# A change to a kernel

A Trainium2 kernel in Tile for eight cores. Each change is traced through the code before it is run; then its result is given, and at the end why.

## The inputs

From the reference program:

~~~python
D_MODEL = 1024
BATCH = 1
SEQ = 2048
DEPTH = 1
CTX_LEN = 256
GRID_W = 64
ROPE_THETA = 10000.0
Q_BLOCK = 128
LN_EPS = 1e-5
RMS_EPS = 1e-6
SUBLN_EPS = 1e-5
MLA_HEADS = 8
MLA_NOPE = 64
MLA_ROPE = 32
MLA_V = 64
MLA_Q_LORA = 384
MLA_KV_LORA = 256
MLA_WIDTH = MLA_HEADS * MLA_V
MLA_SCALE = (MLA_NOPE + MLA_ROPE) ** -0.5
DIFF_HEADS = 4
DIFF_HD = 64
DIFF_WIDTH = DIFF_HEADS * 2 * DIFF_HD
DIFF_SCALE = DIFF_HD ** -0.5
IN_SPLITS = (
    MLA_Q_LORA,
    MLA_KV_LORA,
    MLA_ROPE,
    MLA_WIDTH,
    DIFF_WIDTH,
    DIFF_WIDTH,
    DIFF_WIDTH,
    DIFF_WIDTH,
    2 * D_MODEL,
)
N_IN = sum(IN_SPLITS)
IN_OFFSETS = tuple(int(o) for o in np.cumsum(IN_SPLITS)[:-1])
ALPHA = (2 * DEPTH) ** 0.25
BETA = (8 * DEPTH) ** -0.25
kernel_name = "hybrid_mla_diffattn_dit_layer"
_drawn_inputs = setup_float32
def setup_float32(seed: int = 0) -> dict:
    key = jax.random.key(0)
    ks = jax.random.split(key, 20)
    nrm = lambda k, shape, s: jax.random.normal(k, shape, jnp.float32) * s
    L, D = DEPTH, D_MODEL
    return {
        "x": nrm(ks[0], (BATCH, SEQ, D), 1.0),
        "c": nrm(ks[1], (BATCH, D), 1.0),
        "ctx": nrm(ks[2], (BATCH, CTX_LEN, D), 1.0),
        "c_ctx": nrm(ks[3], (D,), 1.0),
        "w_mod": nrm(ks[4], (L, D, 3 * D), 0.5 * D ** -0.5),
        "b_mod": nrm(ks[5], (L, 3 * D), 0.01),
        "w_in": nrm(ks[6], (L, D, N_IN), D ** -0.5),
        "mla_q_norm": 1.0 + nrm(ks[7], (L, MLA_Q_LORA), 0.01),
        "mla_kv_norm": 1.0 + nrm(ks[8], (L, MLA_KV_LORA), 0.01),
        "w_uq": nrm(ks[9], (L, MLA_Q_LORA, MLA_HEADS * (MLA_NOPE + MLA_ROPE)), MLA_Q_LORA ** -0.5),
        "w_ukv": nrm(ks[10], (L, MLA_KV_LORA, MLA_HEADS * (MLA_NOPE + MLA_V)), MLA_KV_LORA ** -0.5),
        "diff_lambda": nrm(ks[11], (L, 4, DIFF_HD), 0.1),
        "diff_subln": 1.0 + nrm(ks[12], (L, 2 * DIFF_HD), 0.01),
        "w_oa": nrm(ks[13], (L, MLA_WIDTH, D), BETA * MLA_WIDTH ** -0.5),
        "w_ob": nrm(ks[14], (L, DIFF_WIDTH, D), BETA * DIFF_WIDTH ** -0.5),
        "w_out": nrm(ks[15], (L, D, D), BETA * D ** -0.5),
        "ln_g": 1.0 + nrm(ks[16], (L, D), 0.01),
        "ln_b": nrm(ks[17], (L, D), 0.01),
    }
def setup_float32(seed=0):
    import zlib
    import numpy as np
    out = dict(_drawn_inputs(seed))
    spreads = {}
    factors = {'ctx': 8.0,
     'c_ctx': 8.0,
     'b_mod': 8.0,
     'mla_q_norm': 8.0,
     'mla_kv_norm': 8.0,
     'w_uq': 8.0,
     'w_ukv': 6.794,
     'diff_lambda': 8.0,
     'diff_subln': 64.0,
     'w_oa': 6.748,
     'ln_g': 31.871,
     'ln_b': 32.84,
     'w_ob': 3.148}
    for name, (base, spread) in spreads.items():
        noise = np.random.default_rng([zlib.crc32(name.encode()), seed]).standard_normal(out[name].shape)
        drawn = base * np.exp(spread * noise) if base else spread * noise
        out[name] = __import__('jax').numpy.asarray(drawn.astype(out[name].dtype))
    for name, factor in factors.items():
        out[name] = (out[name] * factor).astype(out[name].dtype)
    return out
def setup_inputs():
    return {k: jnp.asarray(v).astype(jnp.bfloat16) for k, v in setup_float32(0).items()}
~~~

## The kernel

This version passes the check below. Parts that the changes do not touch are left out, as marked.

~~~python
import numpy as np
from contextlib import ExitStack
from concourse import mybir
import concourse.bass as bass
from concourse.kernels.custom_comms.mesh import tile_mesh_allgather_device, tile_mesh_alltoall_device
F32 = mybir.dt.float32
R32 = mybir.dt.float32r
BF = mybir.dt.bfloat16
ACT = mybir.ActivationFunctionType
ALU = mybir.AluOpType
AX = mybir.AxisListType
ALL = ("core_a", "core_b", "hbm")
GROUPS = [list(range(8))]
MLA_SCALE = 96.0 ** -0.5
DIFF_SCALE = 64.0 ** -0.5
ALPHA = 2.0 ** 0.25
def input_shard_spec():
    return {
        "x": (None, ALL, None),
        "w_mod": (None, None, ALL),
        "b_mod": (None, ALL),
    }
def _rope_rows(d_dim, half, tok):
    inv = 10000.0 ** (-np.arange(half, dtype=np.float64) / half)
    pos = [tok // 64, tok % 64]
    ang = np.zeros((d_dim, len(tok)))
    for d in range(d_dim):
        ang[d] = pos[d // (2 * half)] * inv[d % half]
    return np.cos(ang), np.sin(ang)
def _rope_perm(d_dim, half):
    p = np.zeros((d_dim, d_dim))
    for d in range(d_dim):
        if d % (2 * half) < half:
            p[d + half, d] = -1.0
        else:
            p[d - half, d] = 1.0
    return p
def kernel(tc, ins, outs):
# ... lines 39 to 43 left out
    for r in range(8):
# ... lines 45 to 47 left out
        td.append(np.tile(np.stack([cd, sd], 1)[:, :, None, :], (2, 1, 2, 1)))
        tq.append(np.tile(np.stack([cq_, sq_], 1), (4, 1, 1)))
# ... lines 50 to 57 left out
    E = mybir.EngineType
    with ExitStack() as st:
        per = st.enter_context(tc.sbuf_pool(name="per", bufs=1, side="left"))
        wgp = st.enter_context(tc.sbuf_pool(name="wgp", bufs=3, side="left"))
        wk = st.enter_context(tc.sbuf_pool(name="wk", bufs=2, side="left"))
        PE_ = tc.sbuf_pool(name="pe", bufs=1, side="right")
        pe = PE_.__enter__()
        WS = tc.sbuf_pool(name="wsm", bufs=3, side="right")
        wsm = WS.__enter__()
        PA = tc.sbuf_pool(name="pa", bufs=1, side="right")
        pa_ = PA.__enter__()
        PG = tc.psum_pool(name="psg0", bufs=8)
        psg0 = PG.__enter__()
        gen_pool = [psg0]
        st.enter_context(tc.manual_schedule(engines={E.PE, E.DVE, E.Activation, E.Pool, E.SP}))
        U = lambda f, *a: (lambda: f(*a))
        def gen(shape, dtype=F32, name="g"):
            return gen_pool[0].tile(shape, dtype, name=name, tag="g")
        def wtile(n, name="wg"):
            return wgp.tile([128, 8, n], BF, name=name, tag="wg")
        def stile(shape, name):
            return wsm.tile(shape, BF, name=name, tag="ws")
        def hold(t, src):
            nc.vector.tensor_copy(t, src)
        cin = per.tile([128, 2, 8], BF, name="cin")
        nc.sync.dma_start(out=cin[:, 0, :], in_=ins["c"][0].rearrange("(p k) -> p k", k=8))
        nc.sync.dma_start(out=cin[:, 1, :], in_=ins["c_ctx"].rearrange("(p k) -> p k", k=8))
        bm = per.tile([1, 384], BF, name="bm")
        nc.sync.dma_start(out=bm[:], in_=ins["b_mod"][0:1, :])
        wm = stile([128, 8, 384], "wm")
        nc.sync.dma_start(out=wm[:], in_=ins["w_mod"][0].rearrange("(p k) n -> p k n", k=8))
        xo = per.tile([128, 2, 1024], BF, name="xo")
        nc.sync.dma_start(out=xo[:], in_=ins["x"][0].rearrange("(i p) d -> p i d", p=128))
        cstb = per.tile([128, 3, 128], BF, name="cstb")
        nc.sync.dma_start(out=cstb[:], in_=cst_d[:, :, :])
        idb, prd = cstb[:, 0, :], cstb[:, 1, :]
        co = pa_.tile([128, 2, 1024], BF, name="co")
        nc.sync.dma_start(out=co[:], in_=ins["ctx"][0].rearrange("(i p) d -> p i d", p=128))
        QTd = per.tile([128, 2048], BF, name="QTd")
        KTd = per.tile([128, 2304], BF, name="KTd")
        Vd = per.tile([128, 18, 129], BF, name="Vd")
        QT = per.tile([97, 2048], R32, name="QT")
        KT = per.tile([97, 2304], R32, name="KT")
        Vm = per.tile([128, 18, 65], BF, name="Vm")
        onf = pe.tile([128, 256], F32, name="onf")
        nc.gpsimd.memset(onf[:], 1.0)
        one4 = per.tile([1, 2, 2], BF, name="one4")
        nc.vector.memset(one4[:], 0.0)
        nc.vector.memset(one4[:, :, 0:1], 1.0)
        onesb = per.tile([128, 128], BF, name="onesb")
        nc.vector.memset(onesb[:], 1.0)
        nc.vector.memset(Vd[:, 0:2, 128:129], 1.0)
        nc.vector.memset(Vm[:, 0:2, 64:65], 1.0)
        nc.vector.memset(QTd[64:128, :], 0.0)
        ones = pe.tile([128, 2], R32, name="ones")
        nc.vector.tensor_copy(ones[:], onf[:, 0:2])
        th = per.tile([128, 2, 8], F32, name="th")
        nc.scalar.activation(th[:], cin[:], ACT.Tanh, scale=0.5)
        s2 = per.tile([128, 2, 8], F32, name="s2")
        nc.vector.scalar_tensor_tensor(s2[:], th[:], 1.0, cin[:], op0=ALU.add, op1=ALU.mult)
        nc.vector.tensor_scalar(s2[:], s2[:], 0.5, None, op0=ALU.mult)
        sc = per.tile([128, 8, 2, 2], BF, name="sc")
        nc.vector.tensor_copy(sc[:, :, :, 0], s2[:].rearrange("p v k -> p k v"))
# ... lines 121 to 129 left out
        m6 = per.tile([128, 3, 2], F32, name="m6")
        nc.vector.tensor_reduce(m6[:], pm[:], axis=AX.X, op=ALU.add)
        mod8 = per.tile([128, 8, 6], F32, name="mod8")
# ... lines 133 to 136 left out
        qnb = pe.tile([128, 5], BF, name="qnb")
        wc1 = stile([128, 8, 288], "wc1")
        wc2 = stile([128, 8, 384], "wc2")
        tabd = pe.tile([128, 2, 2, 256], BF, name="tabd")
        tabq = pe.tile([128, 2, 256], F32, name="tabq")
        wdk, wdq, wdv = wtile(512, "wdk"), wtile(512, "wdq"), wtile(512, "wdv")
        wukv = stile([128, 2, 8, 128], "wukv")
        wukvR = pe.tile([128, 2, 1024], R32, name="wukvR")
        wuqR = pe.tile([128, 3, 768], R32, name="wuqR")
        wcr = pe.tile([128, 2, 128], R32, name="wcr")
# ... lines 147 to 160 left out
        idf = per.tile([128, 128], F32, name="idf")
        nc.vector.tensor_copy(idf[:], idb)
        prq = pe.tile([128, 128], R32, name="prq")
        nc.vector.tensor_copy(prq[:], cstb[:, 2, :])
        xT = pa_.tile([128, 2, 8, 128], BF, name="xT")
        cT = pa_.tile([128, 2, 8, 128], BF, name="cT")
# ... lines 167 to 176 left out
        mod = per.tile([128, 24, 2], F32, name="mod")
        nc.vector.tensor_copy(mod[:].rearrange("p b v -> p (b v)"), mod8[:].rearrange("p r s -> p (r s)"))
        nc.vector.tensor_scalar(mod[:, 8:16, :], mod[:, 8:16, :], 1.0, None, op0=ALU.add)
        wcR = pa_.tile([128, 8, 672], R32, name="wcR")
        hr = pa_.tile([128, 8, 512], R32, name="hr")
        hball = per.tile([128, 8, 512], BF, name="hball")
# ... lines 183 to 189 left out
        craw = pa_.tile([128, 2, 512], F32, name="craw")
# ... lines 191 to 197 left out
        for t in range(2):
            csq = wk.tile([128, 512], R32, name="csq", tag="w1")
# ... lines 200 to 202 left out
        kraw = pa_.tile([128, 256], R32, name="kraw")
# ... lines 204 to 208 left out
        qn = pe.tile([128, 5], F32, name="qn")
        nc.vector.tensor_copy(qn[:], qnb[:])
        cqR = pe.tile([128, 3, 256], R32, name="cqR")
        csqq = []
        for t in range(3):
# ... lines 214 to 216 left out
            csq = wk.tile([128, 256], R32, name="csq", tag=("w2", "w2", "w3")[t])
# ... lines 218 to 228 left out
        ka = pa_.tile([128, 256], F32, name="ka")
        kb = pa_.tile([128, 256], F32, name="kb")
        krs = pe.tile([128, 256], R32, name="krs")
        def rsqrt_steps(dst, src, n, eps, t):
# ... lines 233 to 241 left out
            for _ in range(3):
                steps.append(lambda: v.scalar_tensor_tensor(t[0], dst, -0.5, x, op0=ALU.mult, op1=ALU.mult))
                steps.append(lambda: v.tensor_tensor(t[0], t[0], dst, op=ALU.mult))
                steps.append(lambda: v.scalar_tensor_tensor(dst, t[0], 1.5, dst, op0=ALU.add, op1=ALU.mult))
            return steps
        def rsqrt(*a):
            for f in rsqrt_steps(*a):
                f()
        sK = pe.tile([64, 8, 256], BF, name="sK")
        sQ = pe.tile([64, 8, 256], BF, name="sQ")
        sV = pe.tile([128, 8, 2, 129], BF, name="sV")
        sMV = pe.tile([128, 8, 2, 65], BF, name="sMV")
        nc.gpsimd.memset(sV[:, :, :, 128:129], 1.0)
        nc.gpsimd.memset(sMV[:, :, :, 64:65], 1.0)
        def qk_mm(w, jj):
            pq_ = gen([128, 2, 256])
            for b in range(2):
                j = 2 * jj + b
                for k in range(8):
                    nc.tensor.matmul(pq_[:, b, :], w[:, k, j * 128:(j + 1) * 128], hball[:, k, 256:512], start=(k == 0), stop=(k == 7))
            qk = wk.tile([128, 2, 256], BF, name="qk", tag="w1")
            nc.scalar.copy(qk[:], pq_[:])
            return qk, jj
        def qk_rope(st_, dst, between=()):
            qk, jj = st_
# ... lines 267 to 269 left out
            t1 = wk.tile([128, 2, 256], BF, name="t1", tag="w2")
            nc.vector.tensor_tensor(t1[:], qk[:], tabd[:, 0], op=ALU.mult)
            between[0]()
            t2 = wk.tile([128, 2, 256], BF, name="t2", tag="w3")
# ... lines 274 to 282 left out
        rc6 = pe.tile([128, 3, 6], F32, name="rc6")
# ... lines 284 to 293 left out
        for i in range(6):
            dg = pa_.tile([128, 128], F32, name=f"dgr{i}")
            nc.vector.tensor_scalar(dg[:], idf[:], rc6[:, 2, i:i + 1], None, op0=ALU.mult)
            dgs.append(dg)
        def v_mm(t):
            pv = gen([128, 4, 128])
            for k in range(8):
                nc.tensor.matmul(pv[:].rearrange("p a b -> p (a b)"), hball[:, k, 256 + t * 128:384 + t * 128], wdv[:, k, :], start=(k == 0), stop=(k == 7))
            nc.scalar.copy(sV[:, 0::2, t, 0:128], pv[:])
            nc.scalar.copy(sV[:, 1::2, t, 0:128], pv[:])
# ... lines 304 to 330 left out
        ckv = pe.tile([128, 2, 512], R32, name="ckv")
        for t in range(2):
            nc.vector.scalar_tensor_tensor(ckv[:, t, :], craw[:, t, :], qn[:, 3 + t:4 + t], rkv[:], op0=ALU.mult, op1=ALU.mult)
        rq = pe.tile([128, 2, 256], F32, name="rq")
# ... lines 335 to 339 left out
        PS = tc.sbuf_pool(name="ps", bufs=1, side="right")
        ps_ = PS.__enter__()
        sMK = ps_.tile([64, 8, 256], R32, name="sMK")
        sMQ = ps_.tile([96, 8, 256], R32, name="sMQ")
        def exchange(pairs):
            with tc.collective(replica_groups=GROUPS, shared_outs=[o for o, _ in pairs], sems=len(pairs)) as cc:
                for (o, i), sem in zip(pairs, cc.sems):
                    if len(i.shape) == 3:
                        cc.remote_dma_broadcast_einops(o, i, remote_sem=sem, rearrange="R p S f -> S p R f")
                    else:
                        cc.remote_dma_broadcast_einops(o, i, remote_sem=sem, repeat="R p f -> S p R f")
                for (o, _), sem in zip(pairs, cc.sems):
                    cc.wait_inc(sem, 16, acquire=[o])
        exchange([(KTd[0:64, 256:2304].rearrange("d (r i) -> d r i", r=8), sK[:]),
                  (QTd[0:64, :].rearrange("d (r i) -> d r i", r=8), sQ[:]),
                  (Vd[:, 2:18, :].rearrange("p (r t) d -> p r (t d)", r=8), sV[:].rearrange("p h t d -> p h (t d)"))])
        for jj in range(2):
# ... lines 357 to 377 left out
        def mla_rope():
            pr_ = gen([128, 2, 256])
            for b in range(2):
                for k in range(3):
                    nc.tensor.matmul(pr_[:, b, :], wuqR[:, k, b * 128:(b + 1) * 128], cqR[:, k, :], start=(k == 0), stop=(k == 2))
            qs = ps_.tile([128, 2, 256], R32, name="qs")
            nc.vector.tensor_tensor(qs[:], pr_[:], rq[:], op=ALU.mult)
            ta = ps_.tile([128, 2, 256], F32, name="ta")
            for b in range(2):
                nc.gpsimd.tensor_tensor(ta[:, b, :], qs[:, b, :], tabq[:, 0, :], op=ALU.mult)
            fs["rope"] = qs, ta
        def mla_nope(jj):
            pn = gen([128, 2, 256])
            for b in range(2):
                j = 2 * jj + b
                for k in range(3):
                    nc.tensor.matmul(pn[:, b, :], wuqR[:, k, 256 + j * 128:384 + j * 128], cqR[:, k, :], start=(k == 0), stop=(k == 2))
            for o in range(2):
                nc.vector.tensor_tensor(sMQ[0:64, 4 * jj + o:4 * jj + o + 3:2, :], pn[64 * o:64 * o + 64], rq[64 * o:64 * o + 64], op=ALU.mult)
        def mla_rope_end():
            qs, ta = fs["rope"]
            prt = gen([128, 2, 256])
            nc.tensor.matmul(prt[:], prq[:], qs[:], start=True, stop=True)
            tb = ps_.tile([128, 2, 256], F32, name="tb")
            for b in range(2):
                nc.vector.tensor_tensor(tb[:, b, :], prt[:, b, :], tabq[:, 1, :], op=ALU.mult)
            for hh in range(4):
                nc.vector.tensor_tensor(sMQ[64:96, hh:hh + 5:4, :], ta[32 * hh:32 * hh + 32], tb[32 * hh:32 * hh + 32], op=ALU.add)
        fs = {}
# ... lines 407 to 415 left out
        scr = per.tile([1, 16], BF, name="scr")
        def after(i, src):
            nc.sync.dma_start(out=scr[0:1, i:i + 1], in_=src)
        def gate_load(b):
            base = (672, 2720, 3232, 3744, 4256, 4768)[b]
            wgs[b] = wtile(512)
            nc.sync.dma_start(out=wgs[b][:], in_=w_in[:, :, base:base + 512])
        after(0, sV[0:1, 7, 1, 0:1])
        gate_load(0)
        PS.__exit__(None, None, None)
        WS.__exit__(None, None, None)
        PE_.__exit__(None, None, None)
        PG.__exit__(None, None, None)
        p2 = st.enter_context(tc.sbuf_pool(name="p2", bufs=1, side="left"))
        pp = st.enter_context(tc.sbuf_pool(name="pp", bufs=3, side="left"))
        pst = st.enter_context(tc.psum_pool(name="pst", bufs=2))
        psa = st.enter_context(tc.psum_pool(name="psa", bufs=2))
        psg = st.enter_context(tc.psum_pool(name="psg", bufs=2))
        gen_pool[0] = psg
        gT = p2.tile([128, 8, 256], BF, name="gT")
        thT = p2.tile([128, 16, 256], BF, name="thT")
        def gate_unit(b, jj):
            box = {}
            def mm(i, k0):
                if "p" not in box:
                    box["p"] = gen([128, 2, 256])
                j = 2 * jj + i
                for k in range(k0, k0 + 4):
                    nc.tensor.matmul(box["p"][:, i, :], wgs[b][:, k, j * 128:(j + 1) * 128], hball[:, k, 256:512], start=(k == 0), stop=(k == 7))
            def end():
                pg, j0 = box["p"], b * 4 + 2 * jj
                if b < 2:
                    tg = wk.tile([128, 2, 256], F32, name="tg", tag="w2")
                    nc.scalar.activation(tg[:], pg[:], ACT.Tanh, scale=0.5)
                    nc.vector.scalar_tensor_tensor(gT[:, j0:j0 + 2, :], tg[:], 1.0, pg[:], op0=ALU.add, op1=ALU.mult)
                else:
                    nc.scalar.activation(thT[:, j0 - 8:j0 - 6, :], pg[:], ACT.Tanh, scale=0.5)
            def last():
                mm(1, 4)
                end()
            return [(0.5, U(mm, 0, 0)), (0.5, U(mm, 0, 4)), (0.5, U(mm, 1, 0)), (0.5, last)]
        fo = st.enter_context(tc.sbuf_pool(name="fo", bufs=1, side="right"))
        woab = fo.tile([128, 8, 1024], BF, name="woab")
        wout = fo.tile([128, 8, 1024], BF, name="wout")
        sub = per.tile([128, 1], F32, name="sub")
        subb = per.tile([128, 1], BF, name="subb")
        nc.sync.dma_start(out=subb[:], in_=ins["diff_subln"][0].rearrange("(p o) -> p o", o=1))
        lng = fo.tile([128, 1024], BF, name="lng")
        lnb = fo.tile([128, 1024], BF, name="lnb")
        nc.sync.dma_start(out=lng[:], in_=ins["ln_g"][0].partition_broadcast(128))
        nc.sync.dma_start(out=lnb[:], in_=ins["ln_b"][0].partition_broadcast(128))
        dl = fo.tile([128, 4, 64], BF, name="dl")
# ... lines 468 to 483 left out
        nlam = per.tile([128, 1], F32, name="nlam")
        gbc = fo.tile([128, 1024], BF, name="gbc")
        def prep_lam():
            nc.vector.tensor_scalar(sub[:], subb[:], 0.5 * (1.0 - (0.8 - 0.6)), None, op0=ALU.mult)
            lp = fo.tile([128, 2, 64], F32, name="lp")
            nc.vector.tensor_tensor(lp[:], dl[:, 0::2, :], dl[:, 1::2, :], op=ALU.mult)
            ls = fo.tile([128, 2], F32, name="ls")
            nc.vector.tensor_reduce(ls[:], lp[:], axis=AX.X, op=ALU.add)
            le = fo.tile([128, 2], F32, name="le")
            nc.scalar.activation(le[:], ls[:], ACT.Exp)
            nc.vector.tensor_tensor(nlam[:], le[:, 1:2], le[:, 0:1], op=ALU.subtract)
            nc.vector.tensor_scalar(nlam[:], nlam[:], -(0.8 - 0.6), None, op0=ALU.add)
        def prep_wob(k):
            nc.vector.tensor_scalar(woab[:, 4 + k, :], woab[:, 4 + k, :], sub[:], None, op0=ALU.mult)
        def prep_gate(h):
            pgb = gen([128, 4, 128])
            for j in range(4):
                dg = wk.tile([128, 128], BF, name="dg")
                nc.vector.tensor_scalar(dg[:], idb, mod[:, 16 + h * 4 + j, 0:1], 0.5, op0=ALU.mult, op1=ALU.mult)
                nc.tensor.matmul(pgb[:, j, :], onesb[:], dg[:], start=True, stop=True)
            nc.vector.tensor_copy(gbc[:, h * 512:(h + 1) * 512], pgb[:].rearrange("p a b -> p (a b)"))
        def prep_wout(k):
            nc.vector.tensor_tensor(wout[:, k, :], wout[:, k, :], gbc[:], op=ALU.mult)
        def chunk(Q, rows, c):
            return Q[0:rows, :].rearrange("d (r p i) -> d p r i", r=8, p=2)[:, c // 2, 4 * (c % 2):4 * (c % 2) + 4, :]
        HD = dict(i=0, Q=QTd, K=KTd, mr=64, sr=128, V=Vd, dv=128, scale=DIFF_SCALE)
        HM = dict(i=1, Q=QT, K=KT, mr=96, sr=97, V=Vm, dv=64, scale=MLA_SCALE)
        nmax = p2.tile([128, 2, 4, 4], F32, name="nmax")
        xmax = p2.tile([128, 2, 5], F32, name="xmax")
        rcp = p2.tile([128, 4], F32, name="rcp")
        def max_piece(H, c, qt, g):
            nm, mx = nmax[:, H["i"], c], xmax[:, qt % 2]
            q0 = (4 * (c % 2) + qt) * 256 + (c // 2) * 128
            n = 512 if g < 4 else 256
            pm_ = gen([128, 512])
            nc.tensor.matmul(pm_[:, 0:n], H["Q"][0:H["mr"], q0:q0 + 128], H["K"][0:H["mr"], g * 512:g * 512 + n], start=True, stop=True)
            nc.vector.tensor_reduce(mx[:, g:g + 1], pm_[:, 0:n], axis=AX.X, op=ALU.max)
            if g == 4:
                nc.vector.tensor_reduce(nm[:, qt:qt + 1], mx, axis=AX.X, op=ALU.max, negate=True)
        def max_full(H, c):
            return [(0.26 if g < 4 else 0.13, U(max_piece, H, c, qt, g)) for qt in range(4) for g in range(5)] + [(0.3, U(max_end, H, c))]
        def max_ctx(H, c, u):
            pm_ = gen([128, 2, 256])
            for i in range(2):
                q0 = (4 * (c % 2) + 2 * u + i) * 256 + (c // 2) * 128
                nc.tensor.matmul(pm_[:, i, :], H["Q"][0:H["mr"], q0:q0 + 128], H["K"][0:H["mr"], 0:256], start=True, stop=True)
            nc.vector.tensor_reduce(nmax[:, H["i"], c, 2 * u:2 * u + 2], pm_[:], axis=AX.X, op=ALU.max, negate=True)
        def max_end(H, c):
            nm = nmax[:, H["i"], c]
            ptm = gen([1, 4, 128])
            for qt in range(4):
                nc.tensor.transpose(ptm[:, qt, :], nm[:, qt:qt + 1], idf[:])
            r = H["mr"]
            nc.vector.tensor_copy(chunk(H["Q"], r + 1, c)[r:r + 1], ptm[:])
        oD = [p2.tile([128, 8, 128], BF, name=f"oD{p}") for p in range(2)]
        oM = [p2.tile([128, 8, 64], BF, name=f"oM{p}") for p in range(2)]
        rD = [p2.tile([128, 8, 128], BF, name=f"rD{p}") for p in range(2)]
        rM = [p2.tile([128, 8, 64], BF, name=f"rM{p}") for p in range(2)]
        def norm_d(p):
            od = fo.tile([128, 4, 128], F32, name="od")
            nc.vector.scalar_tensor_tensor(od[:], rD[p][:, 1::2, :], nlam[:], rD[p][:, 0::2, :], op0=ALU.mult, op1=ALU.add)
            sq = fo.tile([128, 4, 128], F32, name="sq")
            nc.vector.tensor_tensor(sq[:], od[:], od[:], op=ALU.mult)
            ms = fo.tile([128, 4], F32, name="ms")
            nc.vector.tensor_reduce(ms[:], sq[:], axis=AX.X, op=ALU.add)
            mt = fo.tile([128, 3, 4], F32, name="mt")
            rsqrt(mt[:, 2], ms[:], 128.0, 1e-5, (mt[:, 0], mt[:, 1]))
            odn = fo.tile([128, 4, 128], BF, name=f"odn{p}")
# ... lines 552 to 554 left out
        def trans(p, m):
            if m == 0:
                fs["oT", p] = fo.tile([128, 8, 128], BF, name=f"oT{p}")
            oT = fs["oT", p]
            ptt = gen([128, 4, 128], BF)
            lo = 4 - 4 * m
            for t in range(4):
                src = fs["odn", p][:, t, :] if m == 0 else rM[p][:, 2 * t:2 * t + 2, :].rearrange("p a b -> p (a b)")
                nc.tensor.transpose(ptt[:, t, :], src, idb)
            nc.vector.tensor_tensor(oT[:, lo:lo + 4, :], ptt[:], gT[:, lo:lo + 4, p * 128:(p + 1) * 128], op=ALU.mult)
        def branch(p, m, h):
            box = {}
            lo = 4 - 4 * m
            def mm(j):
                if j == 0:
                    box["p"] = gen([128, 4, 128])
                    if (m, h) == (0, 0):
                        fs["ub", p] = fo.tile([128, 8, 128], BF, name=f"ub{p}")
                        fs["uT", p] = fo.tile([128, 8, 128], BF, name=f"uT{p}")
                oT, pa = fs["oT", p], box["p"]
                dc = (h * 4 + j) * 128
                for k in range(4):
                    nc.tensor.matmul(pa[:, j, :], woab[:, lo + k, dc:dc + 128], oT[:, lo + k, :], start=(k == 0), stop=(k == 3))
                if j < 3:
                    return
                ub, uT = fs["ub", p], fs["uT", p]
                hs = slice(h * 4, h * 4 + 4)
                if m == 0:
                    nc.vector.scalar_tensor_tensor(ub[:, hs, :], thT[:, 8 + h * 4:12 + h * 4, p * 128:(p + 1) * 128], 1.0, pa[:], op0=ALU.add, op1=ALU.mult)
                else:
                    ua = fo.tile([128, 4, 128], BF, name="ua")
                    nc.vector.scalar_tensor_tensor(ua[:], thT[:, hs, p * 128:(p + 1) * 128], 1.0, pa[:], op0=ALU.add, op1=ALU.mult)
                    nc.vector.tensor_tensor(uT[:, hs, :], ua[:], ub[:, hs, :], op=ALU.add)
            return [(0.27, U(mm, j)) for j in range(4)]
        og = fo.tile([128, 8, 1024], BF, name="og")
        def zhalf(p, h):
            box = {}
            def mm(j0):
                if j0 == 0:
                    box["p"] = gen([128, 512])
                    if h == 0:
                        fs["z"] = fo.tile([128, 1024], F32, name="z")
                        fs["zs"] = fo.tile([128, 12], F32, name="zs")
                z, zs, uT, pz = fs["z"], fs["zs"], fs["uT", p], box["p"]
                for j in range(j0, j0 + 2):
                    nc.tensor.matmul(pz[:], uT[:, j, :], wout[:, j, h * 512:(h + 1) * 512], start=(j == 0), stop=(j == 7))
                if j0 < 6:
                    return
                zq = fo.tile([128, 512], BF, name="zq")
                hs = slice(h * 512, (h + 1) * 512)
                nc.vector.scalar_tensor_tensor(z[:, hs], xo[:, p, hs], ALPHA, pz[:], op0=ALU.mult, op1=ALU.add, accum_out=zs[:, h:h + 1])
                nc.scalar.activation(zq[:], z[:, hs], ACT.Square, accum_out=zs[:, 2 + h:3 + h])
            return [(0.53, U(mm, j0)) for j0 in (0, 2, 4, 6)]
        def lnorm(p):
            z, zs = fs["z"], fs["zs"]
            nc.vector.tensor_tensor(zs[:, 4:5], zs[:, 0:1], zs[:, 1:2], op=ALU.add)
            nc.vector.tensor_scalar(zs[:, 4:5], zs[:, 4:5], 1.0 / 1024, None, op0=ALU.mult)
            nc.vector.tensor_tensor(zs[:, 5:6], zs[:, 2:3], zs[:, 3:4], op=ALU.add)
            nc.vector.tensor_tensor(zs[:, 6:7], zs[:, 4:5], zs[:, 4:5], op=ALU.mult)
            nc.vector.scalar_tensor_tensor(zs[:, 7:8], zs[:, 5:6], 1.0 / 1024, zs[:, 6:7], op0=ALU.mult, op1=ALU.subtract)
            rsqrt(zs[:, 8:9], zs[:, 7:8], 1.0, 1e-5, (zs[:, 9:10], zs[:, 10:11]))
            zn = fo.tile([128, 1024], BF, name="zn")
            nc.vector.tensor_scalar(zn[:], z[:], zs[:, 4:5], zs[:, 8:9], op0=ALU.subtract, op1=ALU.mult)
            nc.vector.tensor_tensor(zn[:], zn[:], lng[:], op=ALU.mult)
            nc.vector.tensor_tensor(zn[:], zn[:], lnb[:], op=ALU.add)
            tile_mesh_allgather_device(tc, og[:], zn[:], "R p f -> S p R f", replica_groups=GROUPS)
            nc.sync.dma_start(out=out[0].rearrange("(r a i) d -> a i r d", r=8, a=2)[p], in_=og[:])
        chunks = [(HD, c) for c in range(4)] + [(HM, c) for c in range(4)]
        ptr = p2.tile([128, 2, 2, 128], BF, name="ptr")
        okf = p2.tile([128, 4, 4], BF, name="okf")
        groups = [(n, g) for n in range(8) for g in range(9)]
        pts = {}
        pos = {}
        def scores(H, c, g):
            ps = pst.tile([128, 2, 4, 128], F32, name="ps")
            for j in range(2):
                kt = 2 * g + j
                nc.tensor.matmul(ps[:, j], H["K"][0:H["sr"], kt * 128:(kt + 1) * 128], chunk(H["Q"], H["sr"], c), start=True, stop=True)
            pt = pp.tile([128, 2, 4, 128], BF, name="pt")
            nc.scalar.activation(pt[:], ps[:], ACT.Exp, scale=H["scale"])
            return pt
        def accumulate(H, po, pt, g, j):
            per_bank = 4 // len(po)
            kt = 2 * g + j
            for qt in range(4):
                nc.tensor.matmul(po[qt // per_bank][:, qt % per_bank, :], pt[:, j, qt, :], H["V"][:, kt, :],
                                 start=(kt == 0 and qt % per_bank == 0), stop=(kt == 17), skip_group_check=True)
        def finish(H, c, po, qts=range(4), rc=None):
            dv, per_bank = H["dv"], len(qts) // len(po)
            rc = wk.tile([128, 4], F32, name="rc") if rc is None else rc
            for bk in range(len(po)):
                nc.vector.reciprocal(rc[:, bk * per_bank:(bk + 1) * per_bank], po[bk][:, :, dv])
            for i, qt in enumerate(qts):
                o = po[i // per_bank][:, i % per_bank, 0:dv]
                r = 4 * (c % 2) + qt
                if dv == 128:
                    nc.vector.tensor_scalar(oD[c // 2][:, r, :], o, rc[:, i:i + 1], None, op0=ALU.mult)
                else:
                    nc.vector.tensor_scalar(oM[c // 2][:, r, :], o, rc[:, i:i + 1], 0.5, op0=ALU.mult, op1=ALU.mult)
        def s_group(i):
            n, g = groups[i]
            H, c = chunks[n]
            pts[i] = scores(H, c, g)
        def pv_group(i, j):
            n, g = groups[i]
            H, c = chunks[n]
            if g == 0 and j == 0:
                nb = 1 if H["dv"] == 64 else 2
                pos[n] = [psa.tile([128, 4 // nb, H["dv"] + 1], F32, name="po") for _ in range(nb)]
            po = pos[n]
            accumulate(H, po, pts[i], g, j)
            if g == 8 and j == 1:
                finish(H, c, po)
                if n < 4:
                    per_bank = 4 // len(po)
                    for bk in range(len(po)):
                        nc.vector.tensor_scalar(okf[:, n, bk * per_bank:(bk + 1) * per_bank], po[bk][:, :, H["dv"]], 1e30, None, op0=ALU.is_lt)
        flg = {}
        def flag(lo, hi):
            w = (hi - lo) * 4
            pf = gen([1, w])
            nc.tensor.matmul(pf[:], onesb[:, 0:1], okf[:, lo:hi, :].rearrange("p a b -> p (a b)"), start=True, stop=True)
            fs_ = p2.tile([1, 2], F32, name=f"fs{lo}")
            nc.vector.tensor_reduce(fs_[:, 0:1], pf[:], axis=AX.X, op=ALU.add)
            fi = p2.tile([1, 1], mybir.dt.int32, name=f"fi{lo}")
            nc.vector.tensor_scalar(fi[:], fs_[:, 0:1], 128.0 * w - 0.5, None, op0=ALU.is_lt)
            flg[lo] = fi
        def redo(lo, hi):
            v = nc.values_load(flg[lo][0:1, 0:1], min_val=0, max_val=1)
            with tc.If(v > 0):
                for n in range(lo, hi):
# ... lines 686 to 688 left out
                    for hq in range(2):
                        po = gen([128, 2, H["dv"] + 1])
                        for g in range(9):
                            ps = gen([128, 2, 2, 128])
                            for j in range(2):
                                kt = 2 * g + j
                                nc.tensor.matmul(ps[:, j], H["K"][0:H["sr"], kt * 128:(kt + 1) * 128], chunk(H["Q"], H["sr"], c)[:, 2 * hq:2 * hq + 2, :], start=True, stop=True)
                            nc.scalar.activation(ptr[:], ps[:], ACT.Exp, scale=H["scale"])
                            for j in range(2):
                                for i in range(2):
                                    nc.tensor.matmul(po[:, i, :], ptr[:, j, i, :], H["V"][:, 2 * g + j, :],
                                                     start=(g + j + i == 0), stop=(g == 8 and j == 1), skip_group_check=True)
                        finish(H, c, [po], (2 * hq, 2 * hq + 1), rcp)
        def send(o, r):
            tile_mesh_alltoall_device(tc, r[:], o[:], replica_groups=GROUPS)
        def run(pieces):
            for _, f in pieces:
                f()
        def spread_over(pieces, lo, hi, slots):
            total = sum(c for c, _ in pieces) + 1e-9
            at = 0.0
            for c, f in pieces:
                slots[min(hi - 1, lo + int((hi - lo) * at / total))].append(f)
                at += c
        whole = lambda pieces: (sum(c for c, _ in pieces), U(run, pieces))
        Z = lambda f, *a: [(0.0, U(f, *a))]
        S3 = 27
        slots = [[[] for _ in range(S3)] for _ in range(8)]
        every = [slots[n][q] for n in range(8) for q in range(S3)]
        for n in range(3):
            H, c = chunks[n + 1]
            spread_over([(0.3, U(max_ctx, H, c, 0)), (0.3, U(max_ctx, H, c, 1)), (0.3, U(max_end, H, c))], 12, 22, slots[n])
        spread_over([p for c in range(4) for p in max_full(HM, c)], 14, 4 * S3 - 2, every)
        spread_over([whole(gate_unit(b, jj)) for b in range(6) for jj in range(2)], 6, 4 * S3, every)
        spread_over([(1, prep_lam)] + [(1, U(prep_wob, k)) for k in range(4)], 2, 20, slots[4])
        spread_over(Z(flag, 0, 4), 3, 4, slots[4])
        spread_over(Z(redo, 0, 4) + Z(send, oD[0], rD[0]) + Z(send, oD[1], rD[1]), 9, 10, slots[4])
        spread_over([(1, U(prep_gate, 0)), (1, U(prep_gate, 1))] + [(1, U(prep_wout, k)) for k in range(8)], 0, S3, slots[4])
        spread_over(Z(norm_d, 0), 20, 21, slots[4])
        spread_over(Z(norm_d, 1), 3, 4, slots[5])
        spread_over([(0.3, U(trans, 0, 0)), whole(branch(0, 0, 0)), whole(branch(0, 0, 1)), (0.3, U(trans, 1, 0)), whole(branch(1, 0, 0)), whole(branch(1, 0, 1))], 3, S3, slots[5])
        spread_over(Z(send, oM[0], rM[0]), 0, 1, slots[6])
        spread_over([(0.3, U(trans, 0, 1)), whole(branch(0, 1, 0)), whole(branch(0, 1, 1)), whole(zhalf(0, 0)), whole(zhalf(0, 1))] + Z(lnorm, 0), 12, S3, slots[6])
        max_ctx(HD, 0, 0)
        max_ctx(HD, 0, 1)
        max_end(HD, 0)
        s_group(0)
        for i, (n, g) in enumerate(groups):
            if i + 1 < len(groups):
                s_group(i + 1)
            for q in range(3):
                for f in slots[n][3 * g + q]:
                    f()
                if q < 2:
                    pv_group(i, q)
        send(oM[1], rM[1])
        trans(1, 1)
        for h in range(2):
            run(branch(1, 1, h))
        for h in range(2):
            run(zhalf(1, h))
        lnorm(1)
~~~

## The check

Each version is built for the chip and then run in the instruction-level simulator with its race detector on. The run must end, and the outputs must be finite and agree with the reference within bounds. A version can fail by a data race, a semaphore race, a deadlock, NaN or inf, wrong values, a read of memory that it has not written, or a refusal by the build. The simulator fills memory that was never written with NaN and refuses most reads of bytes that still belong to an earlier tile. Tile gives a tile its slot at its first write; tiles of one tag take their slots in the order in which the code first writes them, while other ready work may be reordered; a deadlock over slots is found when the kernel is built.

## Change 1, to the kernel above

~~~diff
--- before.py
+++ after.py
@@ -73,6 +73,8 @@
         U = lambda f, *a: (lambda: f(*a))
         def gen(shape, dtype=F32, name="g"):
             return gen_pool[0].tile(shape, dtype, name=name, tag="g")
+        def aux(shape, dtype=F32, name="x"):
+            return psx.tile(shape, dtype, name=name, tag="x")
         def wtile(n, name="wg"):
             return wgp.tile([128, 8, n], BF, name=name, tag="wg")
         def stile(shape, name):
@@ -107,7 +109,7 @@
         onesb = per.tile([128, 128], BF, name="onesb")
         nc.vector.memset(onesb[:], 1.0)
         nc.vector.memset(Vd[:, 0:2, 128:129], 1.0)
-        nc.vector.memset(Vm[:, 0:2, 64:65], 1.0)
+        nc.vector.memset(Vm[:, 0:2, 64:65], 2.0)
         nc.vector.memset(QTd[64:128, :], 0.0)
         ones = pe.tile([128, 2], R32, name="ones")
         nc.vector.tensor_copy(ones[:], onf[:, 0:2])
@@ -252,7 +254,7 @@
         sV = pe.tile([128, 8, 2, 129], BF, name="sV")
         sMV = pe.tile([128, 8, 2, 65], BF, name="sMV")
         nc.gpsimd.memset(sV[:, :, :, 128:129], 1.0)
-        nc.gpsimd.memset(sMV[:, :, :, 64:65], 1.0)
+        nc.gpsimd.memset(sMV[:, :, :, 64:65], 2.0)
         def qk_mm(w, jj):
             pq_ = gen([128, 2, 256])
             for b in range(2):
@@ -427,8 +429,9 @@
         PE_.__exit__(None, None, None)
         PG.__exit__(None, None, None)
         p2 = st.enter_context(tc.sbuf_pool(name="p2", bufs=1, side="left"))
-        pp = st.enter_context(tc.sbuf_pool(name="pp", bufs=3, side="left"))
-        pst = st.enter_context(tc.psum_pool(name="pst", bufs=2))
+        pp = st.enter_context(tc.sbuf_pool(name="pp", bufs=4, side="left"))
+        pst = st.enter_context(tc.psum_pool(name="pst", bufs=3))
+        psx = st.enter_context(tc.psum_pool(name="psx", bufs=1))
         psa = st.enter_context(tc.psum_pool(name="psa", bufs=2))
         psg = st.enter_context(tc.psum_pool(name="psg", bufs=2))
         gen_pool[0] = psg
@@ -438,7 +441,7 @@
             box = {}
             def mm(i, k0):
                 if "p" not in box:
-                    box["p"] = gen([128, 2, 256])
+                    box["p"] = aux([128, 2, 256])
                 j = 2 * jj + i
                 for k in range(k0, k0 + 4):
                     nc.tensor.matmul(box["p"][:, i, :], wgs[b][:, k, j * 128:(j + 1) * 128], hball[:, k, 256:512], start=(k == 0), stop=(k == 7))
@@ -494,23 +497,23 @@
             nc.vector.tensor_tensor(nlam[:], le[:, 1:2], le[:, 0:1], op=ALU.subtract)
             nc.vector.tensor_scalar(nlam[:], nlam[:], -(0.8 - 0.6), None, op0=ALU.add)
         def prep_wob(k):
-            nc.vector.tensor_scalar(woab[:, 4 + k, :], woab[:, 4 + k, :], sub[:], None, op0=ALU.mult)
+            nc.gpsimd.tensor_scalar(woab[:, 4 + k, :], woab[:, 4 + k, :], sub[:], None, op0=ALU.mult)
         def prep_gate(h):
-            pgb = gen([128, 4, 128])
+            pgb = aux([128, 4, 128])
             for j in range(4):
                 dg = wk.tile([128, 128], BF, name="dg")
-                nc.vector.tensor_scalar(dg[:], idb, mod[:, 16 + h * 4 + j, 0:1], 0.5, op0=ALU.mult, op1=ALU.mult)
+                nc.vector.tensor_scalar(dg[:], idb, mod[:, 16 + h * 4 + j, 0:1], 0.5 / ALPHA, op0=ALU.mult, op1=ALU.mult)
                 nc.tensor.matmul(pgb[:, j, :], onesb[:], dg[:], start=True, stop=True)
             nc.vector.tensor_copy(gbc[:, h * 512:(h + 1) * 512], pgb[:].rearrange("p a b -> p (a b)"))
         def prep_wout(k):
-            nc.vector.tensor_tensor(wout[:, k, :], wout[:, k, :], gbc[:], op=ALU.mult)
+            nc.gpsimd.tensor_tensor(wout[:, k, :], wout[:, k, :], gbc[:], op=ALU.mult)
         def chunk(Q, rows, c):
             return Q[0:rows, :].rearrange("d (r p i) -> d p r i", r=8, p=2)[:, c // 2, 4 * (c % 2):4 * (c % 2) + 4, :]
         HD = dict(i=0, Q=QTd, K=KTd, mr=64, sr=128, V=Vd, dv=128, scale=DIFF_SCALE)
         HM = dict(i=1, Q=QT, K=KT, mr=96, sr=97, V=Vm, dv=64, scale=MLA_SCALE)
         nmax = p2.tile([128, 2, 4, 4], F32, name="nmax")
         xmax = p2.tile([128, 2, 5], F32, name="xmax")
-        rcp = p2.tile([128, 4], F32, name="rcp")
+        rcp = p2.tile([128, 4, 1], F32, name="rcp")
         def max_piece(H, c, qt, g):
             nm, mx = nmax[:, H["i"], c], xmax[:, qt % 2]
             q0 = (4 * (c % 2) + qt) * 256 + (c // 2) * 128
@@ -586,84 +589,84 @@
                     nc.vector.scalar_tensor_tensor(ua[:], thT[:, hs, p * 128:(p + 1) * 128], 1.0, pa[:], op0=ALU.add, op1=ALU.mult)
                     nc.vector.tensor_tensor(uT[:, hs, :], ua[:], ub[:, hs, :], op=ALU.add)
             return [(0.27, U(mm, j)) for j in range(4)]
-        og = fo.tile([128, 8, 1024], BF, name="og")
+        og = fo.tile([128, 2, 8, 512], BF, name="og")
+        st6 = fo.tile([128, 2, 6], F32, name="st6")
+        mv = fo.tile([128, 6], F32, name="mv")
+        epst = fo.tile([128, 1], F32, name="epst")
+        nc.gpsimd.memset(epst[:], 1e-5 / ALPHA ** 2)
+        def zx(p, h):
+            fs["z", h] = gen([128, 512])
+            nc.tensor.matmul(fs["z", h][:], idb, xo[:, p, h * 512:(h + 1) * 512], start=True, stop=False)
         def zhalf(p, h):
-            box = {}
-            def mm(j0):
-                if j0 == 0:
-                    box["p"] = gen([128, 512])
-                    if h == 0:
-                        fs["z"] = fo.tile([128, 1024], F32, name="z")
-                        fs["zs"] = fo.tile([128, 12], F32, name="zs")
-                z, zs, uT, pz = fs["z"], fs["zs"], fs["uT", p], box["p"]
-                for j in range(j0, j0 + 2):
-                    nc.tensor.matmul(pz[:], uT[:, j, :], wout[:, j, h * 512:(h + 1) * 512], start=(j == 0), stop=(j == 7))
-                if j0 < 6:
-                    return
-                zq = fo.tile([128, 512], BF, name="zq")
+            pz = fs["z", h]
+            for j in range(8):
+                nc.tensor.matmul(pz[:], fs["uT", p][:, j, :], wout[:, j, h * 512:(h + 1) * 512], start=False, stop=(j == 7))
+            nc.vector.bn_stats(out=st6[:, h, :], in_=pz[:])
+        def lnorm(p, fast):
+            nc.vector.bn_aggr(out=mv[:, 0:2], in_=st6[:])
+            if fast:
+                nc.scalar.activation(mv[:, 2:3], mv[:, 1:2], ACT.Sqrt, bias=epst[:])
+            else:
+                rsqrt(mv[:, 3:4], mv[:, 1:2], 1.0, 1e-5 / ALPHA ** 2, (mv[:, 4:5], mv[:, 5:6]))
+            t, zn = [], []
+            for h in range(2):
+                t.append(fo.tile([128, 512], F32, name=f"zt{h}"))
+                zn.append(fo.tile([128, 512], BF, name=f"zn{h}"))
                 hs = slice(h * 512, (h + 1) * 512)
-                nc.vector.scalar_tensor_tensor(z[:, hs], xo[:, p, hs], ALPHA, pz[:], op0=ALU.mult, op1=ALU.add, accum_out=zs[:, h:h + 1])
-                nc.scalar.activation(zq[:], z[:, hs], ACT.Square, accum_out=zs[:, 2 + h:3 + h])
-            return [(0.53, U(mm, j0)) for j0 in (0, 2, 4, 6)]
-        def lnorm(p):
-            z, zs = fs["z"], fs["zs"]
-            nc.vector.tensor_tensor(zs[:, 4:5], zs[:, 0:1], zs[:, 1:2], op=ALU.add)
-            nc.vector.tensor_scalar(zs[:, 4:5], zs[:, 4:5], 1.0 / 1024, None, op0=ALU.mult)
-            nc.vector.tensor_tensor(zs[:, 5:6], zs[:, 2:3], zs[:, 3:4], op=ALU.add)
-            nc.vector.tensor_tensor(zs[:, 6:7], zs[:, 4:5], zs[:, 4:5], op=ALU.mult)
-            nc.vector.scalar_tensor_tensor(zs[:, 7:8], zs[:, 5:6], 1.0 / 1024, zs[:, 6:7], op0=ALU.mult, op1=ALU.subtract)
-            rsqrt(zs[:, 8:9], zs[:, 7:8], 1.0, 1e-5, (zs[:, 9:10], zs[:, 10:11]))
-            zn = fo.tile([128, 1024], BF, name="zn")
-            nc.vector.tensor_scalar(zn[:], z[:], zs[:, 4:5], zs[:, 8:9], op0=ALU.subtract, op1=ALU.mult)
-            nc.vector.tensor_tensor(zn[:], zn[:], lng[:], op=ALU.mult)
-            nc.vector.tensor_tensor(zn[:], zn[:], lnb[:], op=ALU.add)
-            tile_mesh_allgather_device(tc, og[:], zn[:], "R p f -> S p R f", replica_groups=GROUPS)
-            nc.sync.dma_start(out=out[0].rearrange("(r a i) d -> a i r d", r=8, a=2)[p], in_=og[:])
+                nc.vector.scalar_tensor_tensor(t[h][:], fs["z", h][:], mv[:, 0:1], lng[:, hs], op0=ALU.subtract, op1=ALU.mult)
+                if fast and h == 0:
+                    nc.vector.reciprocal(mv[:, 3:4], mv[:, 2:3])
+            nc.vector.scalar_tensor_tensor(zn[0][:], t[0][:], mv[:, 3:4], lnb[:, 0:512], op0=ALU.mult, op1=ALU.add)
+            t2 = fo.tile([128, 512], BF, name="zt2")
+            nc.scalar.activation(t2[:], t[1][:], ACT.Copy, scale=mv[:, 3:4])
+            nc.vector.tensor_tensor(zn[1][:], t2[:], lnb[:, 512:1024], op=ALU.add)
+            o4 = out[0].rearrange("(r a i) d -> a i r d", r=8, a=2)[p]
+            with tc.collective(replica_groups=GROUPS, shared_outs=[og[:, h] for h in range(2)], sems=2) as cc:
+                for h in range(2):
+                    cc.remote_dma_broadcast_einops(og[:, h], zn[h][:], remote_sem=cc.sems[h], repeat="R p f -> S p R f")
+                for h in range(2):
+                    cc.wait_inc(cc.sems[h], 16, acquire=[og[:, h]])
+            for h in range(2):
+                nc.sync.dma_start(out=o4[:, :, h * 512:(h + 1) * 512], in_=og[:, h])
         chunks = [(HD, c) for c in range(4)] + [(HM, c) for c in range(4)]
         ptr = p2.tile([128, 2, 2, 128], BF, name="ptr")
         okf = p2.tile([128, 4, 4], BF, name="okf")
-        groups = [(n, g) for n in range(8) for g in range(9)]
+        steps_ = [(n, kt) for n in range(8) for kt in range(18)]
         pts = {}
         pos = {}
-        def scores(H, c, g):
-            ps = pst.tile([128, 2, 4, 128], F32, name="ps")
-            for j in range(2):
-                kt = 2 * g + j
-                nc.tensor.matmul(ps[:, j], H["K"][0:H["sr"], kt * 128:(kt + 1) * 128], chunk(H["Q"], H["sr"], c), start=True, stop=True)
-            pt = pp.tile([128, 2, 4, 128], BF, name="pt")
+        def scores(H, c, kt):
+            ps = pst.tile([128, 4, 128], F32, name="ps")
+            nc.tensor.matmul(ps[:], H["K"][0:H["sr"], kt * 128:(kt + 1) * 128], chunk(H["Q"], H["sr"], c), start=True, stop=True)
+            pt = pp.tile([128, 4, 128], BF, name="pt")
             nc.scalar.activation(pt[:], ps[:], ACT.Exp, scale=H["scale"])
             return pt
-        def accumulate(H, po, pt, g, j):
+        def accumulate(H, po, pt, kt):
             per_bank = 4 // len(po)
-            kt = 2 * g + j
             for qt in range(4):
-                nc.tensor.matmul(po[qt // per_bank][:, qt % per_bank, :], pt[:, j, qt, :], H["V"][:, kt, :],
+                nc.tensor.matmul(po[qt // per_bank][:, qt % per_bank, :], pt[:, qt, :], H["V"][:, kt, :],
                                  start=(kt == 0 and qt % per_bank == 0), stop=(kt == 17), skip_group_check=True)
-        def finish(H, c, po, qts=range(4), rc=None):
-            dv, per_bank = H["dv"], len(qts) // len(po)
-            rc = wk.tile([128, 4], F32, name="rc") if rc is None else rc
+        def finish(H, c, po, q0=0, rc=None):
+            dv, n = H["dv"], po[0].shape[1]
+            rc = wk.tile([128, 4, 1], F32, name="rc") if rc is None else rc
+            o = (oD if dv == 128 else oM)[c // 2]
             for bk in range(len(po)):
-                nc.vector.reciprocal(rc[:, bk * per_bank:(bk + 1) * per_bank], po[bk][:, :, dv])
-            for i, qt in enumerate(qts):
-                o = po[i // per_bank][:, i % per_bank, 0:dv]
-                r = 4 * (c % 2) + qt
-                if dv == 128:
-                    nc.vector.tensor_scalar(oD[c // 2][:, r, :], o, rc[:, i:i + 1], None, op0=ALU.mult)
-                else:
-                    nc.vector.tensor_scalar(oM[c // 2][:, r, :], o, rc[:, i:i + 1], 0.5, op0=ALU.mult, op1=ALU.mult)
-        def s_group(i):
-            n, g = groups[i]
+                nc.vector.reciprocal(rc[:, bk * n:(bk + 1) * n, :], po[bk][:, :, dv:dv + 1])
+            for bk in range(len(po)):
+                r = 4 * (c % 2) + q0 + bk * n
+                nc.vector.tensor_tensor(o[:, r:r + n, :], po[bk][:, :, 0:dv], rc[:, bk * n:(bk + 1) * n, :].to_broadcast([128, n, dv]), op=ALU.mult)
+        def s_kt(i):
+            n, kt = steps_[i]
             H, c = chunks[n]
-            pts[i] = scores(H, c, g)
-        def pv_group(i, j):
-            n, g = groups[i]
+            pts[i] = scores(H, c, kt)
+        def pv_kt(i):
+            n, kt = steps_[i]
             H, c = chunks[n]
-            if g == 0 and j == 0:
+            if kt == 0:
                 nb = 1 if H["dv"] == 64 else 2
                 pos[n] = [psa.tile([128, 4 // nb, H["dv"] + 1], F32, name="po") for _ in range(nb)]
             po = pos[n]
-            accumulate(H, po, pts[i], g, j)
-            if g == 8 and j == 1:
+            accumulate(H, po, pts.pop(i), kt)
+            if kt == 17:
                 finish(H, c, po)
                 if n < 4:
                     per_bank = 4 // len(po)
@@ -698,9 +701,7 @@
                                 for i in range(2):
                                     nc.tensor.matmul(po[:, i, :], ptr[:, j, i, :], H["V"][:, 2 * g + j, :],
                                                      start=(g + j + i == 0), stop=(g == 8 and j == 1), skip_group_check=True)
-                        finish(H, c, [po], (2 * hq, 2 * hq + 1), rcp)
-        def send(o, r):
-            tile_mesh_alltoall_device(tc, r[:], o[:], replica_groups=GROUPS)
+                        finish(H, c, [po], 2 * hq, rcp)
         def run(pieces):
             for _, f in pieces:
                 f()
@@ -712,39 +713,42 @@
                 at += c
         whole = lambda pieces: (sum(c for c, _ in pieces), U(run, pieces))
         Z = lambda f, *a: [(0.0, U(f, *a))]
-        S3 = 27
+        S3 = 18
         slots = [[[] for _ in range(S3)] for _ in range(8)]
         every = [slots[n][q] for n in range(8) for q in range(S3)]
         for n in range(3):
             H, c = chunks[n + 1]
-            spread_over([(0.3, U(max_ctx, H, c, 0)), (0.3, U(max_ctx, H, c, 1)), (0.3, U(max_end, H, c))], 12, 22, slots[n])
-        spread_over([p for c in range(4) for p in max_full(HM, c)], 14, 4 * S3 - 2, every)
-        spread_over([whole(gate_unit(b, jj)) for b in range(6) for jj in range(2)], 6, 4 * S3, every)
-        spread_over([(1, prep_lam)] + [(1, U(prep_wob, k)) for k in range(4)], 2, 20, slots[4])
-        spread_over(Z(flag, 0, 4), 3, 4, slots[4])
-        spread_over(Z(redo, 0, 4) + Z(send, oD[0], rD[0]) + Z(send, oD[1], rD[1]), 9, 10, slots[4])
-        spread_over([(1, U(prep_gate, 0)), (1, U(prep_gate, 1))] + [(1, U(prep_wout, k)) for k in range(8)], 0, S3, slots[4])
-        spread_over(Z(norm_d, 0), 20, 21, slots[4])
-        spread_over(Z(norm_d, 1), 3, 4, slots[5])
-        spread_over([(0.3, U(trans, 0, 0)), whole(branch(0, 0, 0)), whole(branch(0, 0, 1)), (0.3, U(trans, 1, 0)), whole(branch(1, 0, 0)), whole(branch(1, 0, 1))], 3, S3, slots[5])
-        spread_over(Z(send, oM[0], rM[0]), 0, 1, slots[6])
-        spread_over([(0.3, U(trans, 0, 1)), whole(branch(0, 1, 0)), whole(branch(0, 1, 1)), whole(zhalf(0, 0)), whole(zhalf(0, 1))] + Z(lnorm, 0), 12, S3, slots[6])
+            spread_over([(0.3, U(max_ctx, H, c, 0)), (0.3, U(max_ctx, H, c, 1)), (0.3, U(max_end, H, c))], 9, 15, slots[n])
+        spread_over([p for c in range(4) for p in max_full(HM, c)], 6, 4 * S3 - 1, every)
+        spread_over([whole(gate_unit(b, jj)) for b in range(6) for jj in range(2)], 3, 4 * S3, every)
+        spread_over([(1, prep_lam)] + [(1, U(prep_wob, k)) for k in range(4)], 0, 6, slots[3])
+        spread_over([(1, U(prep_gate, 0)), (1, U(prep_gate, 1))] + [(1, U(prep_wout, k)) for k in range(8)], 6, S3, slots[3])
+        spread_over(Z(flag, 0, 4), 2, 3, slots[4])
+        spread_over(Z(redo, 0, 4) + Z(exchange, [(rD[p][:], oD[p][:]) for p in range(2)]), 6, 7, slots[4])
+        spread_over(Z(norm_d, 0), 17, 18, slots[4])
+        spread_over(Z(norm_d, 1), 4, 5, slots[5])
+        spread_over([(0.3, U(trans, 0, 0)), whole(branch(0, 0, 0)), whole(branch(0, 0, 1)), (0.3, U(trans, 1, 0)), whole(branch(1, 0, 0)), whole(branch(1, 0, 1))], 5, S3, slots[5])
+        spread_over(Z(exchange, [(rM[0][:], oM[0][:])]), 0, 1, slots[6])
+        spread_over([(0.5, U(zx, 0, 0)), (0.5, U(zx, 0, 1)), (0.3, U(trans, 0, 1)), whole(branch(0, 1, 0)), whole(branch(0, 1, 1)), (2.1, U(zhalf, 0, 0)), (2.1, U(zhalf, 0, 1))], 4, S3, slots[6])
+        spread_over(Z(lnorm, 0, False), 0, 1, slots[7])
         max_ctx(HD, 0, 0)
         max_ctx(HD, 0, 1)
         max_end(HD, 0)
-        s_group(0)
-        for i, (n, g) in enumerate(groups):
-            if i + 1 < len(groups):
-                s_group(i + 1)
-            for q in range(3):
-                for f in slots[n][3 * g + q]:
-                    f()
-                if q < 2:
-                    pv_group(i, q)
-        send(oM[1], rM[1])
+        s_kt(0)
+        s_kt(1)
+        for i, (n, kt) in enumerate(steps_):
+            if i + 2 < len(steps_):
+                s_kt(i + 2)
+            for f in slots[n][kt]:
+                f()
+            pv_kt(i)
+        nc.scalar.activation(mv[:, 5:6], epst[:], ACT.Sqrt)
+        exchange([(rM[1][:], oM[1][:])])
+        for h in range(2):
+            zx(1, h)
         trans(1, 1)
         for h in range(2):
             run(branch(1, 1, h))
         for h in range(2):
-            run(zhalf(1, h))
-        lnorm(1)
+            zhalf(1, h)
+        lnorm(1, True)
~~~

### Trace

1. The hunks, in order.
   - `aux`: a new helper drawing from `psx`, tag "x".
   - `Vm` and `sMV` ones columns: 1.0 becomes 2.0.
   - Pools: `pp` goes from 3 to 4 buffers, `pst` from 2 to 3, and `psx` with 1 is new; `psa` 2 and `psg` 2 stay.
   - `gate_unit` and `prep_gate` take PSUM from `aux`; `prep_gate` scales by `0.5 / ALPHA`.
   - `prep_wob` and `prep_wout` move to GpSimd; `rcp` becomes [128,4,1].
   - `og` is [128,2,8,512]; `st6`, `mv`, `epst` are new; `zx` is new; `zhalf` and `lnorm` are rewritten.
   - `scores`, `accumulate`, `s_kt`, `pv_kt` go by one key tile; `redo` calls the new `finish`.
   - `send` is replaced by `exchange`; the slot table has `S3 = 18`; the tail is reordered.

2. `aux` reads `psx`, which is assigned later in `kernel`. The first callers are `gate_unit` pieces, run from the slot loop after `psx = st.enter_context(...)`. The name is bound by then.

3. Do the 2.0 columns give the old factor? The old `finish` multiplied MLA outputs by 0.5. The sum column is now twice the sum, so its reciprocal carries the 0.5. Context tiles 0:2 come from `Vm`'s memset and the others from `sMV`, and both hold 2.0, so every key tile agrees. The `okf` test runs only for `n < 4`, the diff heads, whose column stays 1.0.

4. PSUM space. A `ps` tile is [128,4,128] F32: 512 × 4 = 2048 bytes, one bank. 3 (`pst`) + 1 (`psx`) + 2 (`psa`) + 2 (`psg`) = 8 banks, all that exist. A diff `po` tile is 2 × 129 × 4 = 1032 bytes, one bank, and two of them fill `psa`. The total fits exactly.

5. SBUF. `pp` goes from 3 × 2048 to 4 × 1024 bytes, a saving of 2048. In `fo`, `z` 4096, `zs` 48, `zq` 1024 and `zn` 2048 leave; `zt0/1` 4096, `zn0/1` 2048, `zt2` 1024, `st6` 48, `mv` 24 and `epst` 4 arrive. `og` stays at 16384 bytes. Growth is about nothing before padding.

6. GpSimd operands. `woab`, `sub`, `wout` and `gbc` are all SBUF tiles. The Trainium skill's PSUM page bars GpSimd from PSUM; none of these four lies there. `sub` is written by `prep_lam`, placed before the `prep_wob` calls in `slots[3]`; `gbc` by the two `prep_gate` calls placed before the `prep_wout` calls.

7. The attention loop. `s_kt(0)` and `s_kt(1)` run first, then step 0 issues `s_kt(2)` and `pv_kt(0)`. Three `ps` tiles are each released by their Exp, and up to three `pt` tiles are live against 4 buffers. At i = 70 `s_kt(72)` opens chunk 4, and at i = 143 nothing more is issued. `pts.pop(i)` follows the write at every step. At `kt == 0` of the next chunk, `po` waits for `finish` and `okf` on the previous one, and these were issued earlier. No cycle arises here.

8. `finish`. For a diff chunk `n = po[0].shape[1]` is 2; rc slices 0:2 and 2:4 and rows r:r+2 line up. For MLA n is 4. In `redo`, `q0 = 2*hq` gives rows 0:2 and 2:4 of the chunk. One PSUM tensor input and one SBUF input per instruction is within the skill's limit of one PSUM tensor input on VectorE. Part of `redo` is left out.

9. Numbers in the new norm. The sum is x + gate·u/ALPHA, the old z over ALPHA, with epsilon over ALPHA². Normalisation is unchanged by that scale, so the values would agree.

10. Now slot 6, where the `zx` pieces are placed. Total cost: 0.5 + 0.5 + 0.3 + 1.08 + 1.08 + 2.1 + 2.1 = 7.66 over slots 4 to 18. `zx(0,0)` lands at 4 + int(0) = 4, `zx(0,1)` at 4 + int(14·0.5/7.66) = 4, `trans(0,1)` at 4 + int(14·1.0/7.66) = 5, the branches at 6 and 8, and the `zhalf` calls at 10 and 14. `lnorm(0, False)` is at slot 0 of chunk 7.

11. How many "g" slots are held? `fs["z", h] = gen([128, 512])` followed at once by a matmul writes each tile, so z0 and z1 each take a slot at chunk 6, step 4. `gen_pool[0] = psg` and `psg` has `bufs=2`. Both slots are now taken.

12. Who asks next? `trans(0, 1)` does `ptt = gen([128, 4, 128], BF)`, same pool and tag; the diff leaves that line alone. Only `gate_unit` and `prep_gate` were moved to `aux`. `ptt` is first written by `nc.tensor.transpose(ptt[:, t, :], src, idb)` and needs z0's or z1's slot.

13. Could z0 or z1 be released before then? Their later accessors are the `start=False` matmuls in `zhalf`, then `bn_stats(... in_=pz[:])`, then in `lnorm` the `scalar_tensor_tensor(t[h][:], fs["z", h][:], ...)`. All lie behind `ptt` in the code, and `zhalf` multiplies `fs["uT", p]`.

14. Could reordering let `zhalf(0, 0)` go ahead of `ptt`? `uT` is written in `branch(0, 1, h)` from `pa`, itself a `gen` tile. Its matmuls read `oT[:, lo + k, :]` with `lo = 0`, rows written by `trans(0, 1)` from `ptt`. The cycle is closed: ptt's slot needs z0 released; z0 needs `zhalf`; `zhalf` needs uT; uT needs oT; oT needs ptt. Being a data cycle, it holds in every order.

15. Does an earlier user of "g" change the count? `max_full` ends in chunk 3, `flag` and `redo` lie in chunk 4, `trans`/`branch` for m = 0 in chunk 5. They only precede z0 and z1 and give their slots back. The two slots stay insufficient. The tail repeats the shape: `zx(1, 0)` and `zx(1, 1)` precede `trans(1, 1)`.

16. Remaining places. `exchange` gets three-dimensional operands, so it takes the "R p S f -> S p R f" arm, with one semaphore per pair. `mv[:, 5:6]` is rewritten by the warm-up Sqrt after `lnorm(0)` used it as scratch, an overlap that Tile tracks. `norm_d` and `rsqrt_steps` are partly left out and carry no weight here.

17. Ranking. The values, PSUM sum and operands show nothing wrong. The two-slot tag "g" held by z0 and z1 while `trans(0, 1)` needs a third tile is certain on every schedule and independent of data. The forecast is a slot deadlock, which the build should find at `ptt` of `trans(0, 1)`.

Verdict before the run: it deadlocks (chance of passing: 3 in 100).

### Result

The version deadlocked.

~~~text
concourse.bass_interp.DeadlockException: Deadlock detected!
Tile g_3461 (needed by I-3462, InstMatmult from kernel.py::566) is waiting for a slot of tag 'g' (without tag= or offset=, a tile's tag is its name) of pool 'psg' (bufs=2); all of that tag's slots are held by g_3449, g_3451.
If the tiles on a line above must be live at the same time, raise bufs= for their tag or give some of them another tag.
Core 0, ins I-3463, InstMatmult from kernel.py::566 deadlocked waiting for instruction I-3462, InstMatmult from kernel.py::566 to start in instruction I-3463
Core 0, ins I-3464, InstMatmult from kernel.py::566 deadlocked waiting for instruction I-3463, InstMatmult from kernel.py::566 to start in instruction I-3464
Core 0, ins I-3466, InstTensorTensor from kernel.py::567 deadlocked waiting for instruction I-3462, InstMatmult from kernel.py::566 to complete in instruction I-3466
Core 0, ins I-3466, InstTensorTensor from kernel.py::567 deadlocked waiting for instruction I-3463, InstMatmult from kernel.py::566 to complete in instruction I-3466
Core 0, ins I-3466, InstTensorTensor from kernel.py::567 deadlocked waiting for instruction I-3465, Inst
~~~

## Trying a fix

Steps 11 to 14 found it: `g_3449` and `g_3451` are z0 and z1, which hold both slots of tag 'g' in `psg`, and `g_3461` is `ptt`, first written by I-3462 at line 566. The `gen` tile in `branch` would wait alike, and so would the tail.

~~~diff
--- before.py
+++ after.py
@@ -560,5 +560,5 @@
                 fs["oT", p] = fo.tile([128, 8, 128], BF, name=f"oT{p}")
             oT = fs["oT", p]
-            ptt = gen([128, 4, 128], BF)
+            ptt = aux([128, 4, 128], BF)
             lo = 4 - 4 * m
             for t in range(4):
@@ -571,5 +571,5 @@
             def mm(j):
                 if j == 0:
-                    box["p"] = gen([128, 4, 128])
+                    box["p"] = aux([128, 4, 128])
                     if (m, h) == (0, 0):
                         fs["ub", p] = fo.tile([128, 8, 128], BF, name=f"ub{p}")
~~~

Only z0 and z1 then hold "g" from `zx` to `lnorm`, while `ptt` and `pa` follow one another through the single "x" slot, each freed by its VectorE read. The gate pieces end in chunk 3, before the first `trans`. Both tiles fit one bank, so PSUM stays at 8. The remaining risk is a fault hidden until now in the rewritten norm or the collectives, whose printed lines show none. Chance of passing: 86 in 100.

The patched version passed the check.

The run confirms that `ptt` and `pa` in the one slot of "x" close the fault, in chunk 6 and in the tail alike, and the check finds no second fault behind it; the patched version was not run on a chip. The patch cures the fault and keeps `zx` early. It gives up overlap: with one slot, each `ptt` or `pa` must wait for the last one's read, also for m = 0, where two "g" slots served. The code shows no other place to mend.

## Why change 1 failed

The rule is that a tile takes its slot at its first write, in the code's order for one tag (both given under the check), and keeps it until its last use. Before the change `zhalf` drew its tile only after both branches and moved the sum into the SBUF tile `z` in the same piece, so no "g" tile stayed live across `trans` or `branch`.

On a chip. The build stops while the instructions are being ordered, so no program exists and nothing reaches a chip.

The trace in hindsight. The forecast of the trace was right, and steps 11 to 14 decided it. Recounting gives the same figures: total 7.66, pieces at slots 4, 4, 5, 6, 8, 10 and 14; 2048 bytes per `ps` tile; eight PSUM banks. Step 14's "in every order" covers only orders that keep the first writes of z0 and z1 ahead of `ptt`'s, as the code's order for one tag does: the link from `ptt` to z0 is a slot and not data, and the patch cuts that link by giving `ptt` another tag. The words "certain on every schedule" in step 17 need the same limit. Step 7 is too wide where it lets every `po` wait for the previous chunk: an MLA chunk takes one of the two `psa` slots, so from chunk 5 on `po` takes a slot of the chunk two before it. The conclusion that no cycle arises there is not affected. Step 15's second place, `zx(1, 0)` and `zx(1, 1)` before `trans(1, 1)`, was not reached by the failing build; in the patched version it passes in the same code order, since the same two lines serve it. The patched version keeps the 2.0 columns, the epsilon scaling and the GpSimd moves, which supports steps 3, 6 and 9 in the simulator only.

To carry over. When an accumulation is opened early so that its PSUM tile stays live across other work, count the live tiles of its tag against `bufs`, and check whether the work needed to finish it must take a slot of the same tag.
